# A change to a kernel

A Trainium2 kernel in raw Bass for eight cores. Each change is traced through the code before it is run; then its result is given, and at the end why.

## The inputs

From the reference program:

~~~python
D_MODEL = 1024
BATCH = 8
SEQ = 2048
DEPTH = 2
HEAD_DIM = 64
CONV_CH = D_MODEL // 4
LRU_WIDTH = D_MODEL // 4
LRU_HEADS = LRU_WIDTH // HEAD_DIM
ATT_WIDTH = D_MODEL // 2
ATT_HEADS = ATT_WIDTH // HEAD_DIM
D_MIX = CONV_CH + LRU_WIDTH + ATT_WIDTH
D_IN_PROJ = 2 * CONV_CH + 2 * LRU_WIDTH + 3 * ATT_WIDTH
IN_SPLITS = (CONV_CH, 2 * CONV_CH, 2 * CONV_CH + LRU_WIDTH, 2 * CONV_CH + 2 * LRU_WIDTH,
             2 * CONV_CH + 2 * LRU_WIDTH + ATT_WIDTH, 2 * CONV_CH + 2 * LRU_WIDTH + 2 * ATT_WIDTH)
CONV_KERNEL = 31
LRU_CONV_KERNEL = 4
LRU_C = 8.0
DILATED_PATTERNS = ((128, 1), (512, 4), (2048, 16))
ROPE_THETA = 10000.0
N_MEM = 256
MEM_HEADS = 4
MEM_HEAD_DIM = D_MODEL // MEM_HEADS
D_FF = 2816
FFN_CONV_KERNEL = 3
EPS = 1e-6
def setup_inputs(seed: int = 0) -> dict:
    key = jax.random.key(seed)
    ks = iter(jax.random.split(key, 40))
    L = DEPTH
    f32 = jnp.float32
    def nrm(shape, fan_in):
        return jax.random.normal(next(ks), shape, f32) * (fan_in ** -0.5)
    def gain(shape):
        return 1.0 + 0.05 * jax.random.normal(next(ks), shape, f32)
    def bias(shape):
        return 0.02 * jax.random.normal(next(ks), shape, f32)
    x = jax.random.normal(next(ks), (BATCH, SEQ, D_MODEL), f32)
    mem = jax.random.normal(next(ks), (BATCH, N_MEM, D_MODEL), f32)
    u = jax.random.uniform(next(ks), (L, LRU_WIDTH), f32, 0.9, 0.999)
    a0 = u ** (1.0 / LRU_C)
    lru_lambda = jnp.log(a0) - jnp.log1p(-a0)
    blk = LRU_WIDTH // LRU_HEADS
    return {
        "x": x,
        "mem": mem,
        "g_mix_pre": gain((L, D_MODEL)),
        "w_in": nrm((L, D_MODEL, D_IN_PROJ), D_MODEL),
        "conv_w": nrm((L, CONV_KERNEL, CONV_CH), CONV_KERNEL),
        "conv_b": bias((L, CONV_CH)),
        "conv_ln_g": gain((L, CONV_CH)),
        "conv_ln_b": bias((L, CONV_CH)),
        "lru_conv_w": nrm((L, LRU_CONV_KERNEL, LRU_WIDTH), LRU_CONV_KERNEL),
        "lru_conv_b": bias((L, LRU_WIDTH)),
        "lru_w_a": nrm((L, LRU_HEADS, blk, blk), blk),
        "lru_b_a": bias((L, LRU_WIDTH)),
        "lru_w_i": nrm((L, LRU_HEADS, blk, blk), blk),
        "lru_b_i": bias((L, LRU_WIDTH)),
        "lru_lambda": lru_lambda,
        "w_out": nrm((L, D_MIX, D_MODEL), D_MIX),
        "g_mix_post": gain((L, D_MODEL)),
        "g_mem_pre": gain((L, D_MODEL)),
        "g_mem_kv": gain((L, D_MODEL)),
        "w_mem_q": nrm((L, D_MODEL, D_MODEL), D_MODEL),
        "w_mem_kv": nrm((L, D_MODEL, 2 * D_MODEL), D_MODEL),
        "w_mem_o": nrm((L, D_MODEL, D_MODEL), D_MODEL),
        "g_mem_post": gain((L, D_MODEL)),
        "g_ffn_pre": gain((L, D_MODEL)),
        "w_up": nrm((L, D_MODEL, 2 * D_FF), D_MODEL),
        "ffn_conv_w": nrm((L, FFN_CONV_KERNEL, 2 * D_FF), FFN_CONV_KERNEL),
        "ffn_conv_b": bias((L, 2 * D_FF)),
        "w_down": nrm((L, D_FF, D_MODEL), D_FF),
        "g_ffn_post": gain((L, D_MODEL)),
    }
~~~

## The kernel

This version passes the check below. Parts that the changes do not touch are left out, as marked.

~~~python
import contextlib
import numpy as np
import concourse.bass as bass
import concourse.mybir as mybir
from concourse.bass_utils import run_bass_kernel_spmd
F32 = mybir.dt.float32
BF16 = mybir.dt.bfloat16
AF = mybir.ActivationFunctionType
ALU = mybir.AluOpType
S = 2048
D = 1024
NL = 2
TB = 512
NTB = 4
NMEM = 256
DFF = 2816
NGC = 22
HT = 1024
# ... lines 19 to 28 left out
NPAR = -(-_o // 8) * 8
W_IN_EXT = 2560
# ... lines 31 to 38 stand in the diff
    return slice(h * HT, (h + 1) * HT)
class Book:
# ... lines 41 to 47 left out
    def hit(self, sem, *events, by=1):
        self.count[sem] += by
        for e in events:
            self.spot[e] = (sem, self.count[sem])
        return self.handles[sem], by
    def due(self, engine, *events):
        args = []
        for e in events:
            if self.past is None:
                continue
            sem, value = self.past.spot[e]
            if self.seen.get((engine, sem), 0) < value:
                self.seen[(engine, sem)] = value
                args.append((self.handles[sem], value))
        return args
    def open_tile(self, tile, banks=1, hold=False, at=None):
        b = self.next_bank if at is None else at
        while at is None and b % banks or any(b + i in self.held for i in range(banks)):
            b = (b + 1) % 8
        self.next_bank = (b + banks) % 8
        emptied = []
        for i in range(b, b + banks):
            if i in self.in_bank and ("emptied", self.in_bank[i]) not in emptied:
                emptied.append(("emptied", self.in_bank[i]))
            self.in_bank[i] = tile
            if hold:
                self.held[i] = tile
        self.bank_of[tile] = b
        return b, emptied
    def close_tile(self, tile):
        self.held = {b: t for b, t in self.held.items() if t != tile}
    def bank(self, tile):
        return self.bank_of[tile] if self.past is None else self.past.bank_of[tile]
# ... lines 81 to 86 left out
    def slot(self, ring, key):
        return (self if self.past is None else self.past).slot_of.get((ring, key), 0)
class Weave:
    def __init__(self):
        self.sides = []
    def add(self, side, delay=0, every=1):
        one = [side, delay, every]
        self.sides.append(one)
        return one
# ... lines 96 to 98 left out
    def tick(self):
        for one in list(self.sides):
            if one[1] > 0:
                one[1] -= 1
            else:
                one[1] = one[2] - 1
                self.step(one)
    def finish(self, *some):
        for one in (some or list(self.sides)):
            while one in self.sides:
                self.step(one)
class Weights:
    def __init__(self):
        self.order = []
        for l in range(NL):
# ... lines 114 to 122 stand in the diff
        self.asked = 0
    def slot(self, w):
        return self.index[w] % 4
def program(nc, bk, wts, dr, sb, psum):
    ps = [psum[:, b * TB:(b + 1) * TB] for b in range(8)]
    XH, HH, PAR, MSK, MEAN, IDENT, CST = (sb[n] for n in ("XH", "HH", "PAR", "MSK", "MEAN", "IDENT", "CST"))
    SQY, SQX, RS, WS = (sb[n] for n in ("SQY", "SQX", "RS", "WS"))
    WV, VS, GW, CSN, RT, QT, KT, VR, PP, P2, OS, R2, CA = (
# ... lines 131 to 137 stand in the diff
    def par(l, name, i=0):
        c = PC[name] + i
        return PAR[:, l, c:c + 1]
    def pair(b):
        return psum[:, b * TB:b * TB + HT]
    def yf(h, c):
        return YFH[h][:, c, :] if c < 4 else YFX[h][:, c - 4, :]
# ... lines 145 to 151 stand in the diff
        for c in range(8):
            for w in bk.due("pe", ("consts",), ("sq", nm, c), *(emptied if c == 0 else [])):
                pe.wait_ge(*w)
            for tq in range(2):
                mm = pe.matmul(ps[b + tq], MEAN, SQY[:, bk.slot("sqy", (nm, c)), tbs(tq)], start=c == 0, stop=c == 7)
            mm.then_inc(*bk.hit("full", ("sq_used", nm, c), *([("full", tile)] if c == 7 else [])))
            yield
        bk.close_tile(tile)
    def pe_stat_x(pe, nm):
        tile = ("norm", nm)
        b, emptied = bk.open_tile(tile, 2, hold=True)
        for c in range(8):
            for tq in range(2):
                for w in bk.due("pe", ("consts",), ("sq", nm, c, tq), *(emptied if c == 0 else [])):
                    pe.wait_ge(*w)
                pe.matmul(ps[b + tq], MEAN, SQX[:, bk.slot("sqx", (nm, c, tq)), :], start=c == 0, stop=c == 7).then_inc(
                    *bk.hit("full", ("sq_used", nm, c, tq), *([("full", tile)] if c == 7 and tq == 1 else [])))
            yield
        bk.close_tile(tile)
# ... lines 171 to 173 left out
        slot, prev = bk.take("rs", 2, nm)
# ... lines 175 to 185 left out
    def act_pre(act, nm):
        l, kind, h = nm
        for c in range(8):
            for tq in range(2):
                slot, prev = bk.take("sqx", 4, (nm, c, tq))
                if nm == FIRST and tq:
                    continue
                for w in bk.due("act", x_made(nm, c), *[("sq_used", *key) for key in prev]):
                    act.wait_ge(*w)
                act.activation(out=SQX[:, slot, :], in_=XH[h][:, c, tbs(tq)], func=AF.Square).then_inc(
                    *bk.hit("sq", ("sq", nm, c, tq)))
            yield
        act_root(act, nm)
        yield
    FIRST = (0, "mix_pre", 0)
    def dve_first(dve):
        for c in range(8):
# ... lines 203 to 205 left out
            dve.tensor_tensor(out=SQX[:, bk.slot("sqx", (FIRST, c, 1)), :], in0=x, in1=x, op=ALU.mult).then_inc(
                *bk.hit("sqv", ("sq", FIRST, c, 1)))
    def x_made(nm, c):
        l, kind, h = nm
        if kind == "mix_pre":
            return ("x_in", h, c // 2) if l == 0 else ("x", (l - 1, "ffn_post", h), c)
# ... lines 212 to 218 stand in the diff
            for w in bk.due("dve", ("rs", nm), x_made(nm, c), *h_free(nm)):
                dve.wait_ge(*w)
            dve.scalar_tensor_tensor(out=HH[h][:, c, :], in0=XH[h][:, c, :], scalar=par(l, "g_" + kind, c),
                                     in1=RS[:, bk.slot("rs", nm), :], op0=ALU.mult, op1=ALU.mult).then_inc(
                *bk.hit("h", ("h", l, kind, c, h), *([("rs_used", nm)] if c == 7 else [])))
            yield
    def dve_post(dve, nm, src):
        l, kind, h = nm
        def scale(c):
            for w in bk.due("dve", ("rs", nm), ("y", l, kind, h, c)):
                dve.wait_ge(*w)
            dve.scalar_tensor_tensor(out=src(h, c), in0=src(h, c), scalar=par(l, "g_" + kind, c), in1=RS[:, bk.slot("rs", nm), :],
                                     op0=ALU.mult, op1=ALU.mult).then_inc(
# ... lines 232 to 241 left out
    def run(side):
        for _ in side:
            pass
    def pe_proj(pe, tile, w, rhs, events, used=False):
        b, emptied = bk.open_tile(tile)
        s = wts.slot(w)
        for kc in range(8):
# ... lines 249 to 251 left out
        mm.then_inc(*bk.hit("full", ("full", tile), *([("w_used", w)] if used else [])))
    def pe_half(pe, tile, w, rhs, events):
        b, emptied = bk.open_tile(tile, 2)
        s = wts.slot(w)
        for tq in range(2):
            for kc in range(8):
                for x in bk.due("pe", *((("w", w), *emptied) if kc + tq == 0 else ()), *events(kc)):
                    pe.wait_ge(*x)
                mm = pe.matmul(ps[b + tq], WS[:, s, kc, :], rhs(kc, tq), start=kc == 0, stop=kc == 7)
        mm.then_inc(*bk.hit("full", ("full", tile), ("w_used", w)))
# ... lines 262 to 268 left out
    def pool_feed(pool, last):
        while wts.asked <= min(last, len(wts.order) - 1):
            n = wts.asked
            w = wts.order[n]
            for x in bk.due("pool", *([("w_used", wts.order[n - 4])] if n >= 4 else [])):
                pool.wait_ge(*x)
            pool.dma_start(out=WS[:, n % 4, :, :], in_=w_source(w)).then_inc(*bk.hit("ws%d" % (n % 4), ("w", w), by=16))
            wts.asked += 1
# ... lines 277 to 281 left out
        for oc in range(8):
# ... lines 283 to 287 left out
        slot, prev = bk.take("sqy", 2, (nm, oc))
# ... lines 289 to 293 left out
        act.copy(out=dst(h, oc), in_=pair(bk.bank(tile))).then_inc(*bk.hit("y", tile, ("emptied", tile)))
    def act_proj_out(act, weave, l, kind, h, free):
        for oc in range(8):
            act_y(act, l, kind, h, oc, yt, free(oc))
            weave.tick()
# ... lines 299 to 304 left out
        for i, (g, tq) in enumerate(GROUPS):
# ... lines 306 to 328 left out
        b, emptied = bk.open_tile(tile)
        for kc in range(8):
# ... lines 331 to 333 left out
        mm.then_inc(*bk.hit("full", ("full", tile)))
# ... lines 335 to 362 left out
        for tq in range(2):
# ... lines 364 to 368 left out
                *bk.hit("bx", ("bx", l, ch, tb), ("emptied", tile)))
        for tq in range(2):
# ... lines 371 to 375 left out
                *bk.hit("bg", ("bg", l, ch, tb), ("emptied", tile)))
# ... lines 377 to 386 left out
        for i, (g, tq) in enumerate(GROUPS):
# ... lines 388 to 424 left out
        tb = 2 * h + tq
        n, slot = rotation(h, g, tq, qk)
        for i, (ab, cs) in enumerate(((0, 0), (1, 1), (0, 1), (1, 0))):
# ... lines 428 to 457 left out
        for tq in range(2):
# ... lines 459 to 476 left out
        for i, (g, tq) in enumerate(GROUPS):
# ... lines 478 to 514 left out
        return sum(len(range(S)[queries]) for _, queries in unit_parts(u))
# ... lines 516 to 536 left out
        b, emptied = bk.open_tile(tile, 2, at=2 * (t % 2))
# ... lines 538 to 550 left out
        mm.then_inc(*bk.hit("full", ("full", tile)))
# ... lines 552 to 571 left out
        src, _ = p_tile(l, u)
# ... lines 573 to 580 left out
        mm.then_inc(*bk.hit("full", ("pv_done", l, u), *([("full", tile)] if t in LAST else []),
                            *([("v_used", l, p, pat)] if m == 3 and i == 1 else [])))
    def pe_beside(pe, l, t):
        for tb in range(NTB):
# ... lines 585 to 611 left out
            mm.then_inc(*bk.hit("full", ("full", tile)))
    def pe_ln(pe, l, tb, kind):
        tile = (kind, l, tb)
        b, emptied = bk.open_tile(tile, at=7)
# ... lines 616 to 619 left out
        mm.then_inc(*bk.hit("full", ("full", tile)))
# ... lines 621 to 624 left out
        a, tq = n // 2, n % 2
        tile = ("lru", l, it, n)
        b, emptied = bk.open_tile(tile, at=6)
        for w in bk.due("pe", *emptied, ("gw", l), ("ub", l, it)):
            pe.wait_ge(*w)
        pe.matmul(ps[6], GW[:, 2 * a + ch, :], UB[:, tbs(tq)], start=True, stop=True).then_inc(*bk.hit("full", ("full", tile)))
# ... lines 631 to 655 left out
        for tb in range(NTB):
# ... lines 657 to 704 left out
        a, tq = n // 2, n % 2
        tile = ("lru", l, it, n)
# ... lines 707 to 709 left out
            *bk.hit("gate", ("gate_e", l, it, a), ("emptied", tile)))
# ... lines 711 to 739 left out
                    pool.tensor_copy(out=UB, in_=U).then_inc(*bk.hit("ub", ("ub", l, tb)))
# ... lines 741 to 744 left out
                    pool.tensor_copy(out=SQ[:, ch, :], in_=AC[tb % 2][:, ch, :]).then_inc(*bk.hit("sqp", ("mean_in", l, ch, tb)))
# ... lines 746 to 748 left out
                    pool.tensor_tensor(out=T1, in0=T2, in1=T2, op=ALU.mult).then_inc(*bk.hit("a2", ("a2", l, tb)))
# ... lines 750 to 754 left out
                        pool.tensor_tensor(out=SQ[:, 2 + ch, :], in0=a, in1=a, op=ALU.mult).then_inc(*bk.hit("sqp", ("norm_in", l, ch, tb)))
# ... lines 756 to 779 left out
        for at, name in ((8, "lru_b_a"), (10, "lru_b_i"), (12, "conv_ln_g"), (14, "conv_ln_b")):
# ... lines 781 to 784 left out
        for tb in range(NTB):
# ... lines 786 to 811 left out
        for tb in range(NTB):
# ... lines 813 to 833 left out
            dve.tensor_tensor(out=T3, in0=T3, in1=U, op=ALU.mult).then_inc(*bk.hit("lru", ("iu", l, it)))
# ... lines 835 to 837 left out
            dve.tensor_tensor(out=T3, in0=T3, in1=T1, op=ALU.mult).then_inc(*bk.hit("lru", ("biu", l, it)))
# ... lines 839 to 846 left out
                dve.tensor_copy(out=CST[:, 16:17], in_=T1[:, HT - 1:HT]).then_inc(*bk.hit("lru", ("carry", l, it)))
            dve.tensor_tensor(out=BG[:, ch, hts(hf)], in0=T1, in1=BG[:, ch, hts(hf)], op=ALU.mult).then_inc(*bk.hit("lru", ("lru_out", l, it)))
# ... lines 849 to 864 left out
        tb, ch = n // 2, n % 2
        before = [("full", ("conv", l, ch_, tb_)) for tb_, ch_ in [((n - 3) // 2, (n - 3) % 2)] if n >= 3]
# ... lines 867 to 874 left out
    def sp_values(sp, l, n):
        p, pat = n // 3, (2, 0, 1)[n % 3]
        slot, prev = bk.take("vr", 5, (p, pat)) if l == 0 else (bk.slot("vr", (p, pat)), [((n - 5) // 3, (2, 0, 1)[(n - 5) % 3])] if n >= 5 else [])
        before = [("v_used", l, *key) for key in prev]
# ... lines 879 to 890 left out
            src = src.rearrange("(k r) c -> k r c", k=128)
# ... lines 892 to 900 stand in the diff
        for c in range(8):
            for w in bk.due("pe", ("sq", nm, c), *(emptied if c == 0 else [])):
                pe.wait_ge(*w)
            mm = pe.matmul(ps[b][:, 0:NMEM], MEAN, SQX[:, bk.slot("sqx", (nm, c)), 0:NMEM], start=c == 0, stop=c == 7)
            mm.then_inc(*bk.hit("full", ("sq_used", nm, c), *([("full", ("norm", nm))] if c == 7 else [])))
            if c % 2:
# ... lines 907 to 981 stand in the diff
        for c in range(8):
            slot, prev = bk.take("sqx", 4, (nm, c))
            for w in bk.due("act", ("memx", l), *[("sq_used", *key) for key in prev]):
                act.wait_ge(*w)
            act.activation(out=SQX[:, slot, 0:NMEM], in_=MT[:, c, :], func=AF.Square).then_inc(*bk.hit("sq", ("sq", nm, c)))
            if c % 2:
# ... lines 988 to 1040 stand in the diff
            for w in bk.due("dve", ("rs", nm), ("memx", l)):
# ... lines 1042 to 1057 stand in the diff
    def conv_buf(gc, which):
        return (UU if which else GT)[:, gc % 2, :]
    def pe_up(pe, weave, l, h):
        for gc, which in UP:
# ... lines 1062 to 1064 left out
    def pe_down(pe, weave, l, h):
        at = {}
        for n, (oc, part) in enumerate(DOWN):
# ... lines 1068 to 1071 left out
            for tq in range(2):
                for i in range(HG):
                    gc = HG * part + i
# ... lines 1075 to 1077 left out
            mm.then_inc(*bk.hit("full", ("wd_used", l, n), *([("full", tile)] if part else [])))
# ... lines 1079 to 1081 left out
        for gc, which in UP:
            cc = gc + NGC * which
            tile = ("up", l, h, gc, which)
# ... lines 1085 to 1108 left out
        for oc in range(8):
# ... lines 1110 to 1116 left out
        for gc, which in UP:
            cc = gc + NGC * which
            tile = ("up", l, h, gc, which)
# ... lines 1120 to 1124 left out
                                     in1=out[:, 1:HT], op0=ALU.mult, op1=ALU.add).then_inc(*bk.hit("tap", ("tap", tile)))
# ... lines 1126 to 1129 left out
                *bk.hit("tap", ("conv", tile), ("emptied", tile)))
            weave.tick()
    def dve_fix(dve, l):
# ... lines 1133 to 1138 left out
        dve.tensor_tensor(out=FIX[:, :, 0], in0=FIX[:, :, 0], in1=w0, op=ALU.mult).then_inc(*bk.hit("fix", ("fix_a", l)))
# ... lines 1140 to 1142 left out
        dve.tensor_tensor(out=FIX[:, :, 0], in0=FIX[:, :, 0], in1=FIX[:, :, 2], op=ALU.add).then_inc(*bk.hit("fix", ("fix_b", l)))
        for w in bk.due("dve", ("fix_b", l)):
            dve.wait_ge(*w)
        for t in range(2):
            ins = dve.tensor_tensor(out=FIX[:, :, t], in0=FIX[:, :, t], in1=bias, op=ALU.add)
        ins.then_inc(*bk.hit("fix", ("fix", l)))
# ... lines 1149 to 1155 stand in the diff
            pool.wait_ge(*w)
        pool.dma_start(out=WD[:, n % 3, :, :], in_=dr["w_dn"][l, oc, :, HG * part:HG * part + HG, :]).then_inc(
            *bk.hit("wd%d" % (n % 3), ("wd", l, n), by=16))
    def pool_product(pool, l, h, gc):
# ... lines 1160 to 1167 stand in the diff
    def pool_ffn(pool, l, h):
        nd = len(DOWN)
        for gc in range(NGC):
# ... lines 1171 to 1181 left out
    with nc.Block() as block:
        @block.tensor
        def _(pe):
            weave = Weave()
            for l in range(NL):
# ... lines 1187 to 1189 left out
                weave.add(pe_stat_y(pe, (l, "mix_post", 0)), 1)
                kv = weave.add(pe_kv_stat(pe, l), 4)
# ... lines 1192 to 1213 stand in the diff
                weave.add(pe_stat_y(pe, (l, "ffn_post", 0)), 1)
                pe_down(pe, weave, l, 0)
# ... lines 1216 to 1223 left out
        def _(act):
            weave = Weave()
            for l in range(NL):
                for h in range(2):
                    act_project(act, weave, l, h)
                act_mix(act, l)
                weave.add(act_kv_norm(act, l), 3)
# ... lines 1231 to 1251 stand in the diff
                act_up(act, weave, l, 0)
                weave.finish()
# ... lines 1254 to 1262 left out
        def _(dve):
# ... lines 1264 to 1268 left out
            dve.memset(MEAN, 1.0 / D).then_inc(*bk.hit("consts", ("consts",)))
            for l in range(NL):
                for h in range(2):
                    dve_project(dve, weave, l, h)
                dve_mix(dve, l)
# ... lines 1274 to 1285 stand in the diff
                dve_fix(dve, l)
                run(dve_pre(dve, (l, "ffn_pre", 1)))
# ... lines 1288 to 1292 left out
            run(dve_post(dve, (NL - 1, "ffn_post", 1), yf))
        @block.gpsimd
# ... lines 1295 to 1301 stand in the diff
        def _(sp):
            for l in range(NL):
                sp.dma_start(out=PAR[:, l, :], in_=dr["par"][l]).then_inc(*bk.hit("setup_sp", ("par",), by=16))
            for c in range(8):
                sp.dma_start(out=XH[0][:, c, :], in_=dr["xT"][c * 128:(c + 1) * 128, hts(0)]).then_inc(
# ... lines 1307 to 1319 left out
def sbuf_map(nc):
    base = -(-nc.sbuf_base // 64) * 64
    t = {}
    def put(name, shape, dtype, offset):
        n = int(np.prod(shape[1:])) * (4 if dtype == F32 else 2)
        t[name] = nc.alloc_sbuf_tensor_at(name, shape, dtype, offset=offset)[:]
        return offset + n
# ... lines 1327 to 1372 left out
    o = put("R2", [128, 2, TB], F32, o)
# ... lines 1374 to 1387 stand in the diff
    put("YFX1", [128, 4, HT], F32, o)
    o = put("GT", [128, 2, HT], F32, o)
# ... lines 1390 to 1393 left out
def build_once(past):
    nc = bass.Bass("TRN2", target_bir_lowering=False)
    dr = {}
    for name, shape in (("xT", [D, S]), ("memT", [D, NMEM]), ("par", [NL, 128, NPAR]), ("w_in", [NL, W_IN_EXT // 128, 128, 8, 128]),
# ... lines 1398 to 1401 left out
        dr[name] = nc.dram_tensor(name, shape, F32, kind="ExternalInput").ap()
    dr["vd"] = nc.dram_tensor("vd", [4, S, 192], BF16).ap()
    dr["xd"] = nc.dram_tensor("xd", [2, 8, 128, HT], F32).ap()
    dr["outT"] = nc.dram_tensor("outT", [D, S], F32, kind="ExternalOutput").ap()
    with contextlib.ExitStack() as es:
        sb = sbuf_map(nc)
        psum = es.enter_context(nc.psum_tensor("psum", [128, 8 * TB], F32))
        handles = {s: es.enter_context(nc.semaphore("s_" + s)) for s in SEMAPHORES}
        bk = Book(handles, past)
# ... lines 1411 to 1413 left out
    _, past = build_once(None)
    nc, _ = build_once(past)
# ... lines 1416 to 1430 left out
def _prep_shared(inp):
    f = lambda a: np.ascontiguousarray(np.asarray(a, dtype=np.float32))
    w_in = f(inp["w_in"])
# ... lines 1434 to 1439 left out
    w_in_ext = np.ascontiguousarray(w_in[:, :, cols])
    assert w_in_ext.shape[2] == W_IN_EXT
    par = np.zeros((NL, 128, NPAR), np.float32)
# ... lines 1443 to 1457 left out
    gw = np.zeros((NL, 4, 128, 128), np.float32)
# ... lines 1459 to 1465 left out
    def tile_w(w):
# ... lines 1467 to 1474 stand in the diff
def kernel(**inputs):
# ... lines 1476 to 1488 left out
~~~

## The check

Each version is built for the chip and then run in the instruction-level simulator with its race detector on. The run must end, and the outputs must be finite and agree with the reference within bounds. A version can fail by a data race, a semaphore race, a deadlock, NaN or inf, wrong values, a read of memory that it has not written, or a refusal by the build. The simulator fills memory that was never written with NaN and refuses most reads of bytes that still belong to an earlier tile.

## Change 1, to the kernel above

~~~diff
--- before.py
+++ after.py
@@ -31,8 +31,8 @@
 SEMAPHORES = ["setup_sp", "setup_pool", "masks", "xin0", "xin1", "xin2", "xin3", "xin4", "sqv", "xst0", "xst1", "xre0", "xre1", "consts", "full", "sq", "rs", "h", "x",
               "y", "ynorm", "ws0", "ws1", "ws2", "ws3", "wv", "gw", "csn0", "csn1", "ones_v", "rope", "rot", "mv0", "mv1", "mv2", "mv3", "xf0", "xf1", "xf2", "vs", "vd0", "vd1",
               "vr0", "vr1", "vr2", "vr3", "vr4", "pexp", "o_out", "rinv", "attn", "diag", "glu_s", "glu", "conv", "ln", "silu",
-              "bx", "bg", "lam", "lamv", "u", "ub", "gate", "decay", "beta", "a2", "sqp", "lru", "memx", "memn", "km", "vm", "qm", "pm",
-              "den", "om", "ug", "halo", "tap", "gelu", "fix", "g", "wd0", "wd1", "wd2", "out"]
+              "bx", "bg", "lam", "lamv", "u", "ub", "gate", "decay", "beta", "a2", "sqp", "lru", "memx", "memn", "km", "vm", "pm",
+              "den", "pn", "am", "bm", "wk0", "wk1", "wq0", "wq1", "wo", "ug", "halo", "tap", "gelu", "fix", "g", "wd0", "wd1", "wd2", "out"]
 def tbs(tb):
     return slice(tb * TB, (tb + 1) * TB)
 def hts(h):
@@ -114,9 +114,7 @@
             for h in range(2):
                 self.order += [("in", l, h, i) for i in (4, 6, 8, 9, 10, 11, 5, 7, 12, 13, 14, 15, 2, 0, 3, 1)]
             self.order += [("out", l, h, oc) for h in range(2) for oc in range(8)]
-            self.order += [("mkv", l, oc) for oc in range(16)]
-            for h in range(2):
-                self.order += [("mq", l, h, oc) for oc in range(8)] + [("mo", l, h, oc) for oc in range(8)]
+            self.order += [("mq", l, j) for j in range(4)] + [("mo", l, j) for j in (0, 1, 2, 3, 6, 7)]
             for h in range(2):
                 self.order += [("up", l, h, gc, which) for gc in range(NGC) for which in range(2)]
         self.index = {w: n for n, w in enumerate(self.order)}
@@ -131,7 +129,7 @@
         sb[n] for n in ("WV", "VS", "GW", "CSN", "RT", "QT", "KT", "VR", "PP", "P2", "OS", "R2", "CA"))
     UPB, STG, X4, TAPS, EYE, SGT, AC, BG, BX, UB, U, T1, T2, T3 = (sb[n] for n in ("UPB", "STG", "X4", "TAPS", "EYE", "SGT", "AC", "BG", "BX", "UB", "U", "T1", "T2", "T3"))
     SQ = SQY.rearrange("p a t -> p (a t)").rearrange("p (a t) -> p a t", a=4)
-    YT, QM, MT, MN, KM, VM, PM, DN = (sb[n] for n in ("YT", "QM", "MT", "MN", "KM", "VM", "PM", "DN"))
+    MT, MN, KM, VM, AM, BM, PM, DN, WK, WQ, WO = (sb[n] for n in ("MT", "MN", "KM", "VM", "AM", "BM", "PM", "DN", "WK", "WQ", "WO"))
     G, WD, GT, UU, YFX, FIX = (sb[n] for n in ("G", "WD", "GT", "UU", "YFX", "FIX"))
     YFH = [HH[h].rearrange("p c t -> p (c t)").bitcast(F32).rearrange("p (c t) -> p c t", c=4) for h in range(2)]
     EPSAP, ONEAP = CST[:, 0:1], CST[:, 1:2]
@@ -145,7 +143,7 @@
     def mixed(kc):
         return CA[:, kc, :] if kc < 2 else (BG[:, kc - 2, :] if kc < 4 else QT[:, kc - 4, :])
     def yt(h, c):
-        return YT[:, c, :]
+        return YFH[h][:, c, :] if c < 4 else YFX[0][:, c - 4, :]
     def pe_stat_y(pe, nm):
         tile = ("norm", nm)
         b, emptied = bk.open_tile(tile, 2, hold=True)
@@ -212,7 +210,7 @@
         return ("x", (l, {"mem_pre": "mix_post", "ffn_pre": "mem_post"}[kind], h), c)
     def h_free(nm):
         l, kind, h = nm
-        return [("full", ("q", l, h, 7))] if kind == "ffn_pre" else []
+        return [("full", ("cs", l, h, 3, 1))] if kind == "ffn_pre" else []
     def dve_pre(dve, nm):
         l, kind, h = nm
         for c in range(8):
@@ -892,9 +890,6 @@
         dst = VR[:, slot, :, :]
         sp.dma_start(out=dst.rearrange("p (m r) c -> p m r c", m=4) if pat == 1 else dst, in_=src).then_inc(
             *bk.hit("vr%d" % slot, ("v_in", l, p, pat), by=16))
-    def CROSS(h):
-        return [(hd, 2 * h + tq) for hd in range(4) for tq in range(2)]
-    CROSSES = CROSS(0) + CROSS(1)
     def pe_kv_stat(pe, l):
         nm = (l, "kv", 0)
         b, emptied = bk.open_tile(("norm", nm), hold=True)
@@ -907,75 +902,90 @@
                 if c == 7:
                     bk.close_tile(("norm", nm))
                 yield
-    def pe_kv(pe, weave, l):
-        for oc in range(8):
-            tile = ("km", l, oc)
-            b, emptied = bk.open_tile(tile)
-            w_ = ("mkv", l, oc)
+    def w_tile(w):
+        if w[0] == "mq" and w[2] >= 4:
+            return WQ[:, w[2] - 4, :, :]
+        if w[0] == "mo" and w[2] in (4, 5):
+            return WO[:, w[2] - 4, :, :]
+        return WS[:, wts.slot(w), :, :]
+    def pe_kv(pe, l, name, i):
+        tile = (name, l, i)
+        b, emptied = bk.open_tile(tile)
+        for o in range(2):
+            oc = 2 * i + o
             for kc in range(8):
-                for w in bk.due("pe", ("w", w_), *emptied, ("memn", l, kc)):
+                for w in bk.due("pe", *emptied, ("wk", l, name, oc // 4), ("memn", l, kc)):
                     pe.wait_ge(*w)
-                mm = pe.matmul(ps[b][:, 0:NMEM], WS[:, wts.slot(w_), kc, :], MN[:, kc, :], start=kc == 0, stop=kc == 7)
-            mm.then_inc(*bk.hit("full", ("full", tile), ("w_used", w_)))
+                mm = pe.matmul(ps[b][:, NMEM * o:NMEM * o + NMEM], WK[:, oc, kc, :], MN[:, kc, :], start=kc == 0, stop=kc == 7)
+        mm.then_inc(*bk.hit("full", ("full", tile)))
+    def pe_a(pe, l, hd, d):
+        tile = ("am", l, hd, d)
+        b, emptied = bk.open_tile(tile, 2)
+        for dd in range(4):
+            for j in (2 * hd, 2 * hd + 1):
+                for w in bk.due("pe", *emptied, ("w", ("mq", l, j)), ("km", l, hd)):
+                    pe.wait_ge(*w)
+                mm = pe.matmul(ps[b + dd // 2][:, NMEM * (dd % 2):NMEM * (dd % 2) + NMEM], w_tile(("mq", l, j))[:, 4 * d + dd, :], KM[:, j, :],
+                               start=j % 2 == 0, stop=j % 2 == 1)
+        mm.then_inc(*bk.hit("full", ("full", tile), *([("w_used", ("mq", l, j)) for j in (2 * hd, 2 * hd + 1)] if d else [])))
+    def pe_b(pe, l, hd, kt):
+        tile = ("bm", l, 2 * hd + kt)
+        b, emptied = bk.open_tile(tile, 2)
+        for n in range(2):
+            for j in (2 * hd, 2 * hd + 1):
+                for w in bk.due("pe", *emptied, ("w", ("mo", l, j)), ("vm", l, hd)):
+                    pe.wait_ge(*w)
+                mm = pe.matmul(ps[b + n], VM[:, j, 128 * kt:128 * kt + 128], w_tile(("mo", l, j))[:, 4 * n:4 * n + 4, :].rearrange("p a c -> p (a c)"),
+                               start=j % 2 == 0, stop=j % 2 == 1)
+        mm.then_inc(*bk.hit("full", ("full", tile), *([("w_used", ("mo", l, j)) for j in (2 * hd, 2 * hd + 1)] if kt else [])))
+    def pe_scores_mem(pe, weave, l, h, hd):
+        for kt in range(2):
+            tile = ("cs", l, h, hd, kt)
+            b, emptied = bk.open_tile(tile, 2)
+            at = NMEM * hd + 128 * kt
+            for tq in range(2):
+                for dc in range(8):
+                    for w in bk.due("pe", *emptied, ("am", l, hd, dc // 4), ("h", l, "mem_pre", dc, h)):
+                        pe.wait_ge(*w)
+                    mm = pe.matmul(ps[b + tq], AM[:, dc, at:at + 128], HH[h][:, dc, tbs(tq)], start=dc == 0, stop=dc == 7)
+            mm.then_inc(*bk.hit("full", ("full", tile)))
             weave.tick()
-        for n in range(8):
-            tile = ("vm", l, n)
-            b, emptied = bk.open_tile(tile)
-            w_ = ("mkv", l, 8 + n)
-            for w in bk.due("pe", ("w", w_), *emptied):
-                pe.wait_ge(*w)
-            for mt in range(2):
-                for kc in range(8):
-                    mm = pe.matmul(ps[b][:, 128 * mt:128 * mt + 128], MN[:, kc, 128 * mt:128 * mt + 128], WS[:, wts.slot(w_), kc, :],
-                                   start=kc == 0, stop=kc == 7)
-            mm.then_inc(*bk.hit("full", ("full", tile), ("w_used", w_)))
-            weave.tick()
-    def pe_q(pe, weave, l, h):
-        for oc in range(8):
-            pe_half(pe, ("q", l, h, oc), ("mq", l, h, oc), lambda kc, tq: HH[h][:, kc, tbs(tq)], lambda kc: [("h", l, "mem_pre", kc, h)])
-            weave.tick()
-    def pe_cross(pe, weave, l, h):
-        late = None
-        for u in CROSS(h):
-            pe_cross_scores(pe, l, u)
-            if late is not None:
-                pe_cross_values(pe, l, late)
-            late = u
-            weave.tick()
-        pe_cross_values(pe, l, late)
-    def pe_cross_scores(pe, l, u):
-        hd, tb = u
-        for mt in range(2):
-            tile = ("cs", l, u, mt)
-            b, emptied = bk.open_tile(tile)
-            for dc in range(2):
-                for w in bk.due("pe", *emptied, ("km", l, 2 * hd + dc), ("qm", l, 2 * hd + dc, tb)):
+    def pe_den_mem(pe, l, h, hd):
+        tile = ("cd", l, h, hd)
+        b, emptied = bk.open_tile(tile, 2)
+        for kt in range(2):
+            for tq in range(2):
+                for w in bk.due("pe", *emptied, ("pm", l, h, hd, kt)):
                     pe.wait_ge(*w)
-                mm = pe.matmul(ps[b], KM[:, 2 * hd + dc, 128 * mt:128 * mt + 128], QM[:, 2 * hd + dc, tbs(tb)], start=dc == 0, stop=dc == 1)
-            mm.then_inc(*bk.hit("full", ("full", tile)))
-    def pe_cross_values(pe, l, u):
-        hd, tb = u
-        i = 2 * CROSSES.index(u)
-        tile = ("cd", l, u)
-        b, emptied = bk.open_tile(tile)
-        for mt in range(2):
-            for w in bk.due("pe", *emptied, ("pm", l, u, mt)):
-                pe.wait_ge(*w)
-            mm = pe.matmul(ps[b], MEAN, PM[:, (i + mt) % 4, :], start=mt == 0, stop=mt == 1)
+                mm = pe.matmul(ps[b + tq], MEAN, PM[:, 2 * hd + kt, tbs(tq)], start=kt == 0, stop=kt == 1)
         mm.then_inc(*bk.hit("full", ("full", tile)))
-        for dc in range(2):
-            tile = ("co", l, u, dc)
-            b, emptied = bk.open_tile(tile)
-            for mt in range(2):
-                for w in bk.due("pe", *emptied, *[("vm", l, n) for n in range(8)]):
+    def pe_s(pe, weave, l, h):
+        for hd in range(4):
+            pe_scores_mem(pe, weave, l, h, hd)
+            if hd:
+                pe_den_mem(pe, l, h, hd - 1)
+    def pe_y_part(pe, l, h, oc, kcs, b, emptied):
+        for tq in range(2):
+            for kc in kcs:
+                for w in bk.due("pe", *emptied, ("bm", l, kc), ("pn", l, h, kc // 2, kc % 2)):
                     pe.wait_ge(*w)
-                mm = pe.matmul(ps[b], VM[:, mt, 256 * hd + 128 * dc:256 * hd + 128 * dc + 128], PM[:, (i + mt) % 4, :],
-                               start=mt == 0, stop=mt == 1)
-            mm.then_inc(*bk.hit("full", ("full", tile)))
-    def pe_mo(pe, weave, l, h):
-        for oc in range(8):
-            pe_half(pe, ("y", l, "mem_post", h, oc), ("mo", l, h, oc), lambda kc, tq: QM[:, kc, tbs(2 * h + tq)],
-                    lambda kc: [("om", l, (kc // 2, 2 * h + tq), kc % 2) for tq in range(2)])
+                mm = pe.matmul(ps[b + tq], BM[:, kc, 128 * oc:128 * oc + 128], PM[:, kc, tbs(tq)], start=kc == 0, stop=kc == 7)
+        if kcs[-1] == 7:
+            mm.then_inc(*bk.hit("full", ("full", ("y", l, "mem_post", h, oc))))
+    def pe_y(pe, weave, l, h):
+        early = 3 if h else 0
+        at = {}
+        for kcs in ((0, 1, 2, 3), (4, 5), (6, 7)):
+            for oc in range(early):
+                if oc not in at:
+                    at[oc] = bk.open_tile(("y", l, "mem_post", h, oc), 2)
+                pe_y_part(pe, l, h, oc, kcs, *at[oc])
+                if kcs[-1] == 7:
+                    weave.tick()
+                if kcs[0] == 0 and oc == 0:
+                    pe_den_mem(pe, l, h, 3)
+        for oc in range(early, 8):
+            pe_y_part(pe, l, h, oc, range(8), *bk.open_tile(("y", l, "mem_post", h, oc), 2))
             weave.tick()
     def act_kv_norm(act, l):
         nm = (l, "kv", 0)
@@ -988,53 +998,44 @@
                 yield
         act_root(act, nm, NMEM)
         yield
-    def act_kv(act, weave, l):
-        for oc in range(8):
-            tile = ("km", l, oc)
-            for w in bk.due("act", ("full", tile)):
-                act.wait_ge(*w)
-            act.copy(out=KM[:, oc, :], in_=ps[bk.bank(tile)][:, 0:NMEM]).then_inc(*bk.hit("km", ("km", l, oc), ("emptied", tile)))
-            weave.tick()
-        for n in range(8):
-            tile = ("vm", l, n)
-            for w in bk.due("act", ("full", tile)):
-                act.wait_ge(*w)
-            act.copy(out=VM[:, :, 128 * n:128 * n + 128], in_=ps[bk.bank(tile)][:, 0:256].rearrange("p (m c) -> p m c", m=2)).then_inc(
-                *bk.hit("vm", ("vm", l, n), ("emptied", tile)))
-            weave.tick()
-    def act_q(act, weave, l, h):
-        for oc in range(8):
-            tile = ("q", l, h, oc)
-            for w in bk.due("act", ("full", tile)):
-                act.wait_ge(*w)
-            act.copy(out=QM[:, oc, hts(h)], in_=pair(bk.bank(tile))).then_inc(*bk.hit("qm", *[("qm", l, oc, 2 * h + tq) for tq in range(2)],
-                                                                                    ("emptied", tile)))
-            weave.tick()
-    def act_cross(act, weave, l, h):
-        late = None
-        for u in CROSS(h):
-            i = 2 * CROSSES.index(u)
-            for mt in range(2):
-                tile = ("cs", l, u, mt)
-                before = [("full", ("co", l, CROSSES[i // 2 - 2], dc)) for dc in range(2)] if i >= 4 else []
-                for w in bk.due("act", ("full", tile), *before):
+    def act_kv(act, l, name, i):
+        tile = (name, l, i)
+        for w in bk.due("act", ("full", tile)):
+            act.wait_ge(*w)
+        act.copy(out=(KM if name == "km" else VM)[:, 2 * i:2 * i + 2, :].rearrange("p a t -> p (a t)"), in_=ps[bk.bank(tile)]).then_inc(
+            *bk.hit(name, (name, l, i), ("emptied", tile)))
+    def act_a(act, l, hd, d):
+        tile = ("am", l, hd, d)
+        for w in bk.due("act", ("full", tile)):
+            act.wait_ge(*w)
+        act.copy(out=AM[:, 4 * d:4 * d + 4, NMEM * hd:NMEM * hd + NMEM], in_=pair(bk.bank(tile)).rearrange("p (a t) -> p a t", a=4)).then_inc(
+            *bk.hit("am", ("am", l, hd, d), ("emptied", tile)))
+    def act_b_mem(act, l, kc):
+        tile = ("bm", l, kc)
+        for w in bk.due("act", ("full", tile)):
+            act.wait_ge(*w)
+        act.copy(out=BM[:, kc, :], in_=pair(bk.bank(tile))).then_inc(*bk.hit("bm", ("bm", l, kc), ("emptied", tile)))
+    def act_s(act, weave, l, h):
+        for hd in range(4):
+            for kt in range(2):
+                tile = ("cs", l, h, hd, kt)
+                for w in bk.due("act", ("full", tile)):
                     act.wait_ge(*w)
-                act.activation(out=PM[:, (i + mt) % 4, :], in_=ps[bk.bank(tile)], func=AF.Exp, scale=1.0 / 16.0).then_inc(
-                    *bk.hit("pm", ("pm", l, u, mt), ("emptied", tile)))
-            if late is not None:
-                act_cross_den(act, l, late)
-            late = u
-            weave.tick()
-        act_cross_den(act, l, late)
-    def act_cross_den(act, l, u):
-        i = CROSSES.index(u)
-        tile = ("cd", l, u)
-        for w in bk.due("act", ("full", tile), *([("om", l, CROSSES[i - 2], 1)] if i >= 2 else [])):
-            act.wait_ge(*w)
-        act.activation(out=DN[:, i % 2, :], in_=ps[bk.bank(tile)], func=AF.Ln, scale=float(D)).then_inc(*bk.hit("den", ("den_ln", l, u), ("emptied", tile)))
-        for w in bk.due("act", ("den_ln", l, u)):
-            act.wait_ge(*w)
-        act.activation(out=DN[:, i % 2, :], in_=DN[:, i % 2, :], func=AF.Exp, scale=-1.0).then_inc(*bk.hit("den", ("den", l, u)))
+                act.activation(out=PM[:, 2 * hd + kt, :], in_=pair(bk.bank(tile)), func=AF.Exp, scale=1.0 / 16.0).then_inc(
+                    *bk.hit("pm", ("pm", l, h, hd, kt), ("emptied", tile)))
+                weave.tick()
+            if hd:
+                act_den_mem(act, l, h, hd - 1)
+    def act_den_mem(act, l, h, hd):
+        tile = ("cd", l, h, hd)
+        n = 4 * h + hd
+        for w in bk.due("act", ("full", tile), *([("pn", l, (n - 2) // 4, (n - 2) % 4, 1)] if n >= 2 else [])):
+            act.wait_ge(*w)
+        act.activation(out=DN[:, n % 2, :], in_=pair(bk.bank(tile)), func=AF.Ln, scale=float(D)).then_inc(
+            *bk.hit("den", ("den_ln", l, h, hd), ("emptied", tile)))
+        for w in bk.due("act", ("den_ln", l, h, hd)):
+            act.wait_ge(*w)
+        act.activation(out=DN[:, n % 2, :], in_=DN[:, n % 2, :], func=AF.Exp, scale=-1.0).then_inc(*bk.hit("den", ("den", l, h, hd)))
     def dve_kv_norm(dve, l):
         nm = (l, "kv", 0)
         for c in range(8):
@@ -1042,16 +1043,40 @@
                 dve.wait_ge(*w)
             dve.scalar_tensor_tensor(out=MN[:, c, :], in0=MT[:, c, :], scalar=par(l, "g_mem_kv", c), in1=RS[:, bk.slot("rs", nm), 0:NMEM],
                                      op0=ALU.mult, op1=ALU.mult).then_inc(*bk.hit("memn", ("memn", l, c), *([("rs_used", nm)] if c == 7 else [])))
-    def dve_cross(dve, weave, l, h):
-        for u in CROSS(h):
-            hd, tb = u
-            for dc in range(2):
-                tile = ("co", l, u, dc)
-                for w in bk.due("dve", ("full", tile), ("den", l, u)):
-                    dve.wait_ge(*w)
-                dve.tensor_tensor(out=QM[:, 2 * hd + dc, tbs(tb)], in0=ps[bk.bank(tile)], in1=DN[:, CROSSES.index(u) % 2, :],
-                                  op=ALU.mult).then_inc(*bk.hit("om", ("om", l, u, dc), ("emptied", tile)))
-            weave.tick()
+    def dve_share(dve, l, h, hd):
+        for kt in range(2):
+            for w in bk.due("dve", ("den", l, h, hd), ("pm", l, h, hd, kt)):
+                dve.wait_ge(*w)
+            p = PM[:, 2 * hd + kt, :]
+            dve.tensor_tensor(out=p, in0=p, in1=DN[:, hd % 2, :], op=ALU.mult).then_inc(*bk.hit("pn", ("pn", l, h, hd, kt)))
+    def some(side, n):
+        for _ in range(n):
+            next(side, None)
+    def pool_wk(pool, l, name, i, *before):
+        for w in bk.due("pool", *before):
+            pool.wait_ge(*w)
+        oc = 4 * i + 8 * (name == "vm")
+        pool.dma_start(out=WK[:, 4 * i:4 * i + 4, :, :], in_=dr["w_mkv"][l, oc:oc + 4].rearrange("a p k c -> p a k c")).then_inc(
+            *bk.hit("wk%d" % i, ("wk", l, name, i), by=16))
+    def pool_cross(pool, l):
+        pool_wk(pool, l, "km", 0, ("attn", l, 3, 3))
+        pool_feed(pool, wts.index[("out", l, 0, 5)])
+        pool_wk(pool, l, "km", 1)
+        pool_feed(pool, wts.index[("mq", l, 2)])
+        for i in range(2):
+            for w in bk.due("pool", ("full", ("y", l, "mix_post", 1, 7))):
+                pool.wait_ge(*w)
+            pool.dma_start(out=WQ[:, 2 * i:2 * i + 2, :, :], in_=dr["w_mq"][l, 4 + 2 * i:6 + 2 * i].rearrange("a p k c -> p a k c")).then_inc(
+                *bk.hit("wq%d" % i, *[("w", ("mq", l, 4 + 2 * i + j)) for j in range(2)], by=16))
+            pool_feed(pool, wts.index[("mq", l, 3)])
+        for i in range(2):
+            pool_wk(pool, l, "vm", i, ("full", ("km", l, 3)))
+        pool_feed(pool, wts.index[("mo", l, 3)])
+        for w in bk.due("pool", ("full", ("am", l, 3, 1))):
+            pool.wait_ge(*w)
+        pool.dma_start(out=WO, in_=dr["w_mo"][l, 4:6].rearrange("a p k c -> p a k c")).then_inc(
+            *bk.hit("wo", *[("w", ("mo", l, j)) for j in (4, 5)], by=16))
+        pool_feed(pool, wts.index[("up", l, 0, 0, 0)] + 3)
     UP = [(gc, which) for gc in range(NGC) for which in range(2)]
     DOWN = [(0, 0), (1, 0), (0, 1), (1, 1)] + [(oc, part) for oc in range(2, 8) for part in range(2)]
     HG = NGC // 2
@@ -1149,7 +1174,7 @@
     def pool_wd(pool, l, n):
         oc, part = DOWN[n % len(DOWN)]
         if n == 0:
-            before = [("y_used", l, "mem_post", 1, 7)]
+            before = [("full", ("y", l, "mem_post", 1, 7))]
         else:
             before = [("wd_used", l, n - 3)] if n >= 3 else []
         for w in bk.due("pool", *before):
@@ -1160,8 +1185,6 @@
         before = []
         if gc == 0:
             before = [("full", ("y", l, "ffn_post", 0, 7))] if h else []
-        if h == 0 and gc == 16:
-            before = [("y_used", l, "mem_post", 1, c) for c in range(8)]
         for w in bk.due("pool", ("gelu", l, h, gc), ("conv", ("up", l, h, gc, 1)), *before):
             pool.wait_ge(*w)
         pool.tensor_tensor(out=G[:, gc, :], in0=conv_buf(gc, 0), in1=conv_buf(gc, 1), op=ALU.mult).then_inc(*bk.hit("g", ("g", l, h, gc)))
@@ -1192,22 +1215,32 @@
                 pe_proj_out(pe, weave, l, "out", "mix_post", 0, mixed)
                 weave.finish(kv)
                 weave.add(pe_stat_y(pe, (l, "mix_post", 1)), 1)
-                pre = weave.add(pe_stat_x(pe, (l, "mem_pre", 0)), 4)
+                pre = weave.add(pe_stat_x(pe, (l, "mem_pre", 0)), 3)
                 pe_proj_out(pe, weave, l, "out", "mix_post", 1, mixed)
-                pe_kv(pe, weave, l)
-                weave.finish(pre)
-                pre = weave.add(pe_stat_x(pe, (l, "mem_pre", 1)), 1)
-                pe_q(pe, weave, l, 0)
+                for i in range(4):
+                    pe_kv(pe, l, "km", i)
+                    weave.tick()
                 weave.finish()
-                pe_cross(pe, weave, l, 0)
+                for hd in range(4):
+                    for d in range(2):
+                        pe_a(pe, l, hd, d)
+                weave.add(pe_stat_x(pe, (l, "mem_pre", 1)), 2)
+                pe_s(pe, weave, l, 0)
+                for i in range(4):
+                    pe_kv(pe, l, "vm", i)
+                    weave.tick()
+                    if i == 0:
+                        pe_den_mem(pe, l, 0, 3)
+                weave.finish()
+                for kc in range(8):
+                    pe_b(pe, l, kc // 2, kc % 2)
                 weave.add(pe_stat_y(pe, (l, "mem_post", 0)), 1)
-                pe_mo(pe, weave, l, 0)
-                pre = weave.add(pe_stat_x(pe, (l, "ffn_pre", 0)), 4)
-                pe_q(pe, weave, l, 1)
-                pe_cross(pe, weave, l, 1)
+                pe_y(pe, weave, l, 0)
+                weave.add(pe_stat_x(pe, (l, "ffn_pre", 0)), 3)
+                pe_s(pe, weave, l, 1)
                 weave.add(pe_stat_y(pe, (l, "mem_post", 1)), 1)
-                pe_mo(pe, weave, l, 1)
-                weave.finish(pre)
+                pe_y(pe, weave, l, 1)
+                weave.finish()
                 weave.add(pe_stat_x(pe, (l, "ffn_pre", 1)), 6, 3)
                 pe_up(pe, weave, l, 0)
                 weave.finish()
@@ -1231,21 +1264,32 @@
                 act_proj_out(act, weave, l, "mix_post", 0, lambda c: [])
                 weave.finish()
                 act_root(act, (l, "mix_post", 0))
-                weave.add(act_pre(act, (l, "mem_pre", 0)), 3)
-                act_proj_out(act, weave, l, "mix_post", 1, lambda c: [("y_used", l, "mix_post", 0, c)])
+                weave.add(act_pre(act, (l, "mem_pre", 0)), 2)
+                act_proj_out(act, weave, l, "mix_post", 1, lambda c: [("y_used", l, "mix_post", 0, c)] if c >= 4 else [])
                 weave.add(act_root_side(act, (l, "mix_post", 1)))
-                act_kv(act, weave, l)
+                for i in range(4):
+                    act_kv(act, l, "km", i)
+                    weave.tick()
                 weave.finish()
-                weave.add(act_pre(act, (l, "mem_pre", 1)))
-                act_q(act, weave, l, 0)
+                for hd in range(4):
+                    for d in range(2):
+                        act_a(act, l, hd, d)
+                weave.add(act_pre(act, (l, "mem_pre", 1)), 1)
+                act_s(act, weave, l, 0)
+                for i in range(4):
+                    act_kv(act, l, "vm", i)
+                    weave.tick()
+                    if i == 0:
+                        act_den_mem(act, l, 0, 3)
                 weave.finish()
-                act_cross(act, weave, l, 0)
-                act_proj_out(act, weave, l, "mem_post", 0, lambda c: [("y_used", l, "mix_post", 1, c)])
+                for kc in range(8):
+                    act_b_mem(act, l, kc)
+                act_proj_out(act, weave, l, "mem_post", 0, lambda c: [("y_used", l, "mix_post", 1, c)] if c >= 4 else [])
                 weave.add(act_root_side(act, (l, "mem_post", 0)))
-                weave.add(act_pre(act, (l, "ffn_pre", 0)), 3)
-                act_q(act, weave, l, 1)
-                act_cross(act, weave, l, 1)
-                act_proj_out(act, weave, l, "mem_post", 1, lambda c: [("y_used", l, "mem_post", 0, c)])
+                weave.add(act_pre(act, (l, "ffn_pre", 0)), 2)
+                act_s(act, weave, l, 1)
+                act_den_mem(act, l, 1, 3)
+                act_proj_out(act, weave, l, "mem_post", 1, lambda c: [("y_used", l, "mem_post", 0, c)] if c >= 4 else [])
                 weave.finish()
                 weave.add(act_root_side(act, (l, "mem_post", 1)), 1)
                 weave.add(act_pre(act, (l, "ffn_pre", 1)), 5, 3)
@@ -1274,12 +1318,21 @@
                 dve_kv_norm(dve, l)
                 for h in range(2):
                     run(dve_post(dve, (l, "mix_post", h), yt))
-                    run(dve_pre(dve, (l, "mem_pre", h)))
-                dve_cross(dve, weave, l, 0)
-                run(dve_post(dve, (l, "mem_post", 0), yt))
-                weave.add(dve_pre(dve, (l, "ffn_pre", 0)), 3)
-                dve_cross(dve, weave, l, 1)
-                weave.finish()
+                    if h == 0:
+                        run(dve_pre(dve, (l, "mem_pre", 0)))
+                for hd in range(4):
+                    dve_share(dve, l, 0, hd)
+                run(dve_pre(dve, (l, "mem_pre", 1)))
+                post, pre = dve_post(dve, (l, "mem_post", 0), yt), dve_pre(dve, (l, "ffn_pre", 0))
+                some(post, 4)
+                dve_share(dve, l, 1, 0)
+                some(post, 2)
+                dve_share(dve, l, 1, 1)
+                run(post)
+                dve_share(dve, l, 1, 2)
+                some(pre, 4)
+                dve_share(dve, l, 1, 3)
+                run(pre)
                 weave.add(dve_post(dve, (l, "mem_post", 1), yt), 3, 3)
                 dve_up(dve, weave, l, 0)
                 weave.finish()
@@ -1295,7 +1348,7 @@
         def _(pool):
             for l in range(NL):
                 pool_project(pool, l)
-                pool_feed(pool, wts.index[("up", l, 0, 0, 0)] + 3)
+                pool_cross(pool, l)
                 for h in range(2):
                     pool_ffn(pool, l, h)
         @block.sync
@@ -1374,14 +1427,18 @@
     o = put("AC1", [128, 2, TB], F32, o)
     put("EYE", [128, 32], BF16, o)
     t["AC"] = [t["AC0"], t["AC1"]]
-    o = put("QM", [128, 8, S], BF16, z)
-    o = put("YT", [128, 8, HT], F32, o)
-    put("PM", [128, 4, TB], BF16, o)
-    o = put("MT", [128, 8, NMEM], F32, o)
-    put("DN", [128, 2, TB], F32, o)
+    put("WQ", [128, 4, 8, 128], BF16, z)
+    o = put("PM", [128, 8, HT], BF16, z)
+    o = put("AM", [128, 8, 4 * NMEM], BF16, o)
     o = put("MN", [128, 8, NMEM], BF16, o)
+    put("WO", [128, 2, 8, 128], BF16, o)
     o = put("KM", [128, 8, NMEM], BF16, o)
-    put("VM", [128, 2, D], BF16, o)
+    o = put("VM", [128, 8, NMEM], BF16, o)
+    o += 4 * HT * 4
+    put("WK", [128, 8, 8, 128], BF16, o)
+    o = put("BM", [128, 8, D], BF16, o)
+    put("DN", [128, 2, HT], F32, o)
+    put("MT", [128, 8, NMEM], F32, o)
     o = put("G", [128, NGC, HT], BF16, z)
     o = put("YFX0", [128, 4, HT], F32, o)
     o = put("WD", [128, 3, NGC // 2, 128], BF16, o)
@@ -1467,8 +1524,8 @@
         L_, K_, N_ = w.shape
         return np.ascontiguousarray(w.reshape(L_, K_ // 128, 128, N_ // 128, 128).transpose(0, 3, 2, 1, 4))
     return {
-        "par": par, "w_in": tile_w(w_in_ext), "gw": gw, "w_out": tile_w(f(inp["w_out"])), "w_mq": tile_w(f(inp["w_mem_q"])),
-        "w_mkv": tile_w(f(inp["w_mem_kv"])), "w_mo": tile_w(f(inp["w_mem_o"])), "w_up": tile_w(f(inp["w_up"])),
+        "par": par, "w_in": tile_w(w_in_ext), "gw": gw, "w_out": tile_w(f(inp["w_out"])), "w_mq": np.ascontiguousarray(f(inp["w_mem_q"]).transpose(0, 2, 1)).reshape(NL, 8, 128, 8, 128),
+        "w_mkv": tile_w(f(inp["w_mem_kv"])), "w_mo": f(inp["w_mem_o"]).reshape(NL, 8, 128, 8, 128), "w_up": tile_w(f(inp["w_up"])),
         "w_dn": tile_w(f(inp["w_down"])), "cos": cosT, "sin": sinT, "msk": msk,
         "ident": np.concatenate([np.eye(128, dtype=np.float32), np.tile(np.eye(32, dtype=np.float32), (4, 1))], axis=1),
     }
~~~

### Trace

1. Hunks in order.
- SEMAPHORES: drops `qm` and `om`; adds `pn`, `am`, `bm`, `wk0/1`, `wq0/1`, `wo`.
- Weight order: `mkv` leaves; 4 `mq` and 6 `mo` tiles remain in the four WS slots.
- `yt` now lives in `YFH[h]` (the bytes of HH[h]) and `YFX[0]`.
- `h_free` waits for the tile `cs(l,h,3,1)`.
- PE: new `pe_kv`, `pe_a`, `pe_b`, `pe_scores_mem`, `pe_den_mem`, `pe_s`, `pe_y`.
- ACT and DVE: copies for KM, VM, AM and BM, `act_s`, `act_den_mem`, `dve_share`.
- Pool: `pool_wk`, `pool_cross`; two waits on `y_used` are changed or removed.
- Engine programs reordered; SBUF map changed; `w_mq` transposed, `w_mo` plainly reshaped.

2. Map, bytes from z. PM 0–16384 with WQ on its first 8192; AM to 32768; MN to 36864; KM to 40960 with WO on it; VM to 45056. The hole of `4 * HT * 4` = 16384 ends at 61440. G is 22·1024·2 = 45056, so YFX0 fills exactly that hole. WK and BM share 61440–77824; DN and MT share 77824–86016.

3. Does an overlay clobber a live tile?
- WO over KM waits for `("full", ("am", l, 3, 1))`, PE's last KM read.
- The second WK load waits for `("full", ("km", l, 3))`, the last read of the first.
- BM chunk 0 is copied after its own `full`, which follows every `vm` matmul; the Trainium skill's TensorE page says matmuls start and complete in program order.
- The first DN write needs a `cd` tile, hence `pm`, `cs`, `am`, `km` and `memn`, so every MT chunk has been read.
- WD waits for `("full", ("y", l, "mem_post", 1, 7))`, after the last BM read.
The wait that gates the MT load is left out, so MT's new place at 77824 cannot be checked against the mixing buffers.

4. Is `yt` inside HH safe? `mix_post` writes HH[h] after an out-projection `full`, which follows the in-projections that read HH. `dve_pre` for `mem_pre` writes bf16 chunk c into f32 chunk c//2, and waits for `x_made(nm, c)`; c//2 never exceeds c. The adding lines of `dve_post` are left out, but the wait is on their event. For c ≥ 4, `y_used` still guards YFX0.

5. Are the products right? `w_mq` becomes [l, j, dout, din chunk, din]. `pe_a` contracts dout over j = 2hd and 2hd+1 against `KM[:, j, :]`, giving a 128×256 block per din chunk: four blocks in two banks, matching the rearrange with a=4. `pe_b` contracts VM's value rows with `w_mo` rows into [mem, 1024]. `pe_y` then sums kc = 2hd+kt over BM and PM. Groups sharing a bank run one after another, so a later `start` clears only bits of a finished group.

6. Weight feed: `mo 0` waits for `w_used mq 0` (`pe_a` hd 0, d 1); `mo 6` waits for `mo 0` (`pe_b` hd 0, kt 1). `mo 4` and `mo 5` come through WO beforehand. No circle appears there.

7. DN: ACT uses `n % 2` with n = 4h+hd, DVE `hd % 2`; the parity agrees. Reuse waits for `pn` of n−2, kt 1.

8. Weaving, h = 0. PE adds `pe_stat_x mem_pre 1` with delay 2, so chunk c is at tick 3+c. ACT uses delay 1: chunk c at tick 2+c, root at tick 10. Eight ticks come from the scores and four from `vm`, so the root falls after `vm 1`, the same point as PE's chunk 7. DVE runs all four `dve_share` before `dve_pre(mem_pre 1)`. Share 3 needs `den(0,3)`, made after `vm 0` and needing no `mem_pre 1` root. This half flows.

9. Weaving, h = 1. DVE's order is printed:
`dve_share(dve, l, 1, 2)`, `some(pre, 4)`, `dve_share(dve, l, 1, 3)`, `run(pre)`.
Here `pre` is `dve_pre(dve, (l, "ffn_pre", 0))`. Its first wait is `bk.due("dve", ("rs", nm), x_made(nm, c), ...)`. So DVE waits for the root of `ffn_pre 0` before share 3 of h = 1. Is that root produced without share 3?

10. ACT: `weave.add(act_pre(act, (l, "ffn_pre", 0)), 2)` stands just before `act_s(act, weave, l, 1)`. Ticks 1 and 2 only lower the delay; chunk 0 is at tick 3, chunk 7 at tick 10, `act_root` at tick 11. `act_s` gives 4·2 = 8 ticks, so chunks 0–5. `act_den_mem(act, l, 1, 3)` gives none. Ticks 9, 10 and 11 follow `act_y` of oc 0, 1 and 2 of `mem_post 1`. Therefore `rs` of `ffn_pre 0` comes after ACT has passed `full(y, mem_post, 1, 2)`. This takes one generator step per tick; the body of `Weave.step` is left out, but `finish` loops over it until the side is gone, which fits one step.

11. PE, checked separately: `pe_stat_x(pe, (l, "ffn_pre", 0))` has delay 3, so chunk c is at tick 4+c. `pe_s` gives 8 ticks, hence chunks 0–4. In `pe_y` with `early = 3`, the passes (0,1,2,3) and (4,5) do not tick; only `if kcs[-1] == 7` does. Ticks 9, 10 and 11 follow the (6,7) parts of oc 0, 1 and 2, and chunk 7, the norm tile's `full`, is at tick 11.

12. What does the (6,7) part need? `pe_y_part` waits for `("pn", l, h, kc // 2, kc % 2)`; with kc = 6 that is `("pn", l, 1, 3, 0)`, incremented only by `dve_share(dve, l, 1, 3)`. The circle:
- DVE at `some(pre, 4)` waits for `rs` of `ffn_pre 0`.
- That root needs the norm tile's `full`, from PE after the (6,7) parts of oc 0–2.
- PE at oc 0, kc 6 waits for `pn(l,1,3,0)`.
- That instruction stands behind `some(pre, 4)` on DVE, a strict FIFO queue by the skill's PSUM page.

13. Could earlier ticks break it? The ACT and PE sides are both added after the `mem_post 0` projection, so its ticks do not count. PE's `weave.finish()` comes only after `pe_y(pe, weave, l, 1)`. ACT is also held at `act_y` oc 0, whose tile needs kc 6 and 7. Do the earlier shares get through? Share 0 needs `den(1,0)`, after ACT tick 4 (x chunks 0 and 1); share 1 needs tick 6 (chunks 0–3); share 2 needs tick 8 (0–5), with `post` run out by then. Execution plausibly reaches share 2 and then stops in layer 0.

14. Weighing. The circle depends on no timing: in-order queues and printed tick counts fix it, twice over, on ACT and on PE. MT's new place is only an unchecked possibility, and values, overlays and feed close. The forecast is that the run stops for ever in the second half's memory attention of layer 0, with DVE waiting for the `ffn_pre 0` root and PE waiting for the last normalised share.

Verdict before the run: it deadlocks (chance of passing: 4 in 100).

### Result

The version deadlocked.

~~~text
DeadlockException: Deadlock detected!
simulate(): machine quiescent with 5 timeline(s) still parked — deadlock:
  Core 0: ACT waits for PE, PE waits for ACT.
  Core 0: ACT is stuck at I-14546 (EventSemaphore, just before kernel.py:289): s_full (Sem114) is 438 and must be >= 439. PE I-4286 (Matmult, kernel.py:972) would add 1, but comes 28 instructions after I-4258, where PE is stuck; 785 more instructions would add to it.
  Core 0: PE is stuck at I-4258 (EventSemaphore, just before kernel.py:972): s_y (Sem119) is 24 and must be >= 25. ACT I-14548 (TensorCopy, kernel.py:292) would add 1, but comes 2 instructions after I-14546, where ACT is stuck; 71 more instructions would add to it.
  Core 0: SP is stuck at I-20544 (EventSemaphore, just before kernel.py:495): s_x (Sem118) is 24 and must be >= 33. DVE I-17332 (TensorTensor, kernel.py:237) would add 1, but comes 45 instructions after I-17287, where DVE is stuck; 71 more instructions would add to it.
  Core 0: DVE is stuck at I-17287 (EventSemaphore, just before kernel.py:219): s_rs (Sem116) is 24 and must be >= 26. ACT I-14563 (Activation, kernel.py:175) would add 1, but comes 17 instructions after I-14546, where ACT is stuck; 43 more instructions would add to it.
  Core 0: PL is stuck at I-19215 (EventSemaphore, just before kernel.py:273): s_full (Sem114) is 438 and must be >= 461. PE I-4286 (Matmult, kernel.py:972) would add 1, but comes 28 instructions after I-4258, where PE is stuck; 785 more instructions would add to it.
~~~

## Trying a fix

The message shows a circle on PE alone, ahead of the one of steps 9 to 12. PE stands before line 972 and wants s_y 25. Sixteen mix_post copies and eight mem_post 0 copies make 24, so 25 is ("emptied", ("y", 0, "mem_post", 1, 0)). I-4286 is 28 instructions on: 8 + 12 + 4 matmuls and four pn waits, so PE opens oc 2. `ffn_pre 0` still holds a pair: PL's 461 is 438 plus 8 y, 6 and 8 statistics and one up. Three pairs are left, but `early = 3` with `pe_den_mem(pe, l, h, 3)` opens four tiles, so oc 2 gets the pair of oc 0, whose kc 6 and 7 come later. DVE at line 219 wants s_rs 26, as step 12 found. A repair has to open at most three tiles before the (6,7) parts and put share 3 ahead of `pre`; `early = 2` keeps the den tile where it is.

~~~diff
--- before.py
+++ after.py
@@ -974,5 +974,5 @@
             mm.then_inc(*bk.hit("full", ("full", ("y", l, "mem_post", h, oc))))
     def pe_y(pe, weave, l, h):
-        early = 3 if h else 0
+        early = 2 if h else 0
         at = {}
         for kcs in ((0, 1, 2, 3), (4, 5), (6, 7)):
@@ -1331,5 +1331,4 @@
                 run(post)
                 dve_share(dve, l, 1, 2)
-                some(pre, 4)
                 dve_share(dve, l, 1, 3)
                 run(pre)
~~~

Now oc 0, the den tile and oc 1 fill the three free pairs. The `mem_post 1` norm tile opens at tick 10, after oc 1 is complete, on the pair of oc 0, which ACT can empty; oc 2 then takes the den tile's pair. Share 3 needs only `den(1,3)`, so the (6,7) parts run and the `ffn_pre 0` root follows. Tick counts stay. The risk is a hidden race or deadlock later, such as MT's new place; passing is likelier than not. Chance of passing: 77 in 100.

The patched version passed the check.

The pass confirms that the two lines together suffice; neither was run alone, and the patched version was not run on a chip. They cure both circles, giving up oc 2's early parts and four `ffn_pre` 0 chunks ahead of share 3.

"a circle on PE alone": the message names ACT and PE. "has to open at most three": issuing the statistics up to `bk.close_tile(tile)` ahead of `pe_y`, with ACT's squares and root of `ffn_pre 0` ahead of `act_den_mem(act, l, 1, 3)`, would free a pair; share 3 could then stay behind `some(pre, 4)`.

## Why change 1 failed

The rule is the code's `open_tile`: a reused bank waits for its emptying, and ACT empties an output tile only after its `full`. Before the change `pe_half` issued every matmul of a tile before the next tile was opened, so no reused pair belonged to an unfinished output.

The second circle has its own rule: on an in-order queue, a wait must not stand ahead of the instruction that its own producer needs, as `some(pre, 4)` stood ahead of share 3. A chip would hang too: these are real waits on in-order queues.

The trace in hindsight. The run stopped in another circle than the one the trace forecast. Step 9 decided the trace's verdict: DVE issues `some(pre, 4)` before share 3. That circle is real in the printed order and DVE does stand at `s_rs`, but PE never got to its part of it.

Step 12's "PE at oc 0, kc 6 waits for `pn(l,1,3,0)`" names a wait that stands in the code but is not reached in the failing run. Step 14, "PE waiting for the last normalised share", fails likewise.

No step ran `open_tile` through `pe_y`; 2 held + 2·4 = 10 banks were wanted, where the patched version wants 2 + 2·3 = 8. Steps 10 and 11 count ticks rightly, and ACT stops at output 0 as step 13 says. The patched version has neither circle. MT's gate in step 3 rests on left-out lines; the pass shows no race there.

To carry over. When a change keeps several PSUM tiles unfinished at once, run the bank allocator over all open and held tiles, woven statistics tiles included, and check that no tile needs the bank of one whose remaining matmuls are issued later on the same queue.
